# A change to a kernel

A Trainium2 kernel in raw Bass. Each change is traced through the code before it is run; then its result is given, and at the end why.

## The inputs

From the reference program:

~~~python
D_MODEL = 1024
BATCH = 1
SEQ = 256
DEPTH = 4
N_MIXERS = 3
EPS = 1e-6
SB_HEAD_DIM = 64
SB_HEADS = D_MODEL // SB_HEAD_DIM
Q_BLOCK = 128
CHUNK = 128
SG_WIDTH = D_MODEL
SG_GROUPS = 8
SG_HEAD_DIM = SG_WIDTH // SG_GROUPS
SSM_GROUP = 16
SSM_GROUPS = D_MODEL // SSM_GROUP
SSM_STATE = 64
DT_MIN = 1e-3
DT_MAX = 1e-1
D_FF = 2816
CONV_K = 3
N_A = (DEPTH + 2) // 3
N_B = (DEPTH + 1) // 3
N_C = DEPTH // 3
DEPTH_2 = 1
GRID_W = 64
CTX_LEN = 256
ROPE_THETA = 10000.0
V_HEAD_DIM = 128
QK_NOPE_DIM = 128
QK_ROPE_DIM = 64
Q_LORA_RANK = 256
KV_LORA_RANK = 256
MLA_HEADS = D_MODEL // (2 * V_HEAD_DIM)
MLA_WIDTH = MLA_HEADS * V_HEAD_DIM
QK_HEAD_DIM = QK_NOPE_DIM + QK_ROPE_DIM
HGRN_KEY_DIM = 128
HGRN_VAL_DIM = 128
HGRN_HEADS = D_MODEL // (2 * HGRN_VAL_DIM)
HGRN_WIDTH = HGRN_HEADS * HGRN_KEY_DIM
CHUNK_2 = 64
MIX_WIDTH = MLA_WIDTH + HGRN_HEADS * HGRN_VAL_DIM
IN_COLS = sum(IN_SIZES)
D_FF_2 = -(-8 * D_MODEL // (3 * 256)) * 256
_drawn_inputs = setup_inputs
def setup_inputs(seed=0):
    out = dict(first_inputs(seed))
    for name, value in second_inputs(seed + 1).items():
        if name != "x":
            out[name + "_2"] = value
    return out
def setup_inputs(seed=0):
    import zlib
    import numpy as np
    out = dict(_drawn_inputs(seed))
    spreads = {}
    factors = {'sg_norm_g': 2.915,
     'ssm_lam_re': 8.0,
     'ssm_log_dt': 2.725,
     'ssm_b_re': 3.581,
     'ssm_b_im': 3.573,
     'ssm_c_re': 3.613,
     'ssm_c_im': 3.474,
     'ffn_conv_b': 4.426,
     'ctx_2': 4.007,
     'g_norm_mix_2': 3.686,
     'g_norm_ffn_2': 3.736,
     'g_q_norm_2': 8.0,
     'w_uq_2': 2.977,
     'g_kv_norm_2': 8.0,
     'lb_fwd_2': 7.446,
     'lb_bwd_2': 8.0,
     'g_hgrn_norm_2': 8.0}
    for name, (base, spread) in spreads.items():
        noise = np.random.default_rng([zlib.crc32(name.encode()), seed]).standard_normal(out[name].shape)
        drawn = base * np.exp(spread * noise) if base else spread * noise
        out[name] = __import__('jax').numpy.asarray(drawn.astype(out[name].dtype))
    for name, factor in factors.items():
        out[name] = (out[name] * factor).astype(out[name].dtype)
    return out
~~~

## The kernel

This version passes the check below. Parts that the changes do not touch are left out, as marked.

~~~python
from contextlib import ExitStack
import numpy as np
import concourse.bass as bass
from concourse import mybir
F32 = mybir.dt.float32
R32 = mybir.dt.float32r
BF16 = mybir.dt.bfloat16
ALU = mybir.AluOpType
ACT = mybir.ActivationFunctionType
AX = mybir.AxisListType
P = 128
T = 256
D = 1024
KT = D // P
EPS = 1e-6
UNIT = 2048
RING = 3
# ... lines 18 to 23 left out
STARTS = [sum(n for _, n in PLAN[:i]) for i in range(len(PLAN) + 1)]
# ... lines 25 to 28 left out
BEHIND_FFN = 2, 4, 6
# ... lines 30 to 38 left out
def parts(n, cut, late=False):
# ... lines 40 to 43 left out
def quarters(d):
    first, second, whole = slice(0, CH // 2), slice(CH // 2, CH), slice(0, CH)
    return ((first, whole), (second, second)) if d == 0 else ((first, first), (second, whole))
# ... lines 47 to 58 left out
CI, CNU, CNO, CON, CMK, CTR, CRT, CTB, CRO = 0, 128, 256, 384, 512, 640, 768, 832, 896
NCST = 960
QHEADS = 4
NOPE, ROPE = 128, 64
CH = 64
IN0 = STARTS[13]
RAW_USED = IN0 + 6,
ITEMS, OUT0 = IN0 + 8, IN0 + 14
class Tally:
    def __init__(self):
        self.u = 0
        self.s = 0
        self.pp = 0
        self.norm = 0
        self.op = 0
        self.up = 0
        self.hid = 0
        self.acc = 0
        self.att = 0
        self.xn = 0
        self.normed = 0
        self.wide = 0
        self.free = 0
        self.rows = 0, 3
        self.bank = 0
def program(nc, wst, mst, crow, vec, cst, xin, sgw, sgb, sbc, ctxin, ropes, out):
    with ExitStack() as ctx:
        def sb(name, shape, dt=F32):
            return ctx.enter_context(nc.sbuf_tensor(name, shape, dt))
        def sem(name):
            return ctx.enter_context(nc.semaphore(name))
        raw = sb("raw", [P, RING, UNIT])
        whi = sb("whi", [P, RING, UNIT], R32)
        wlo = sb("wlo", [P, RING, UNIT], R32)
        XH = sb("XH", [P, KT, 2 * T], R32)
        XL = sb("XL", [P, KT, 2 * T], R32)
        HH = sb("HH", [P, 2, T], R32)
        HL = sb("HL", [P, 2, T], R32)
        def halves(h, turned):
            k = 2 * (h - FT // 2 + 2)
            return (XH[:, k:k + 2, T:2 * T], XL[:, k:k + 2, T:2 * T]) if turned and k >= 0 else (HH[:, :, :], HL[:, :, :])
        def up_unit(u0, j, turned):
            return u0 + j if j < 2 else u0 + 2 + 3 * (j // 2 - 1) + j % 2 - (turned and j >= FT - 2)
        def down_unit(u0, h, turned):
            return u0 + 4 + 3 * h + (2 if turned and h == FT // 2 - 3 else -2 if h == FT // 2 - 1 else 0)
        XT = sb("XT", [P, KT, T])
        AR = sb("AR", [P, 20480])
# ... lines 106 to 113 left out
        PS = ctx.enter_context(nc.psum_tensor("PS", [P, 8, 512], F32))
# ... lines 115 to 189 left out
        QU = (IN0 + 6 - sum(n for _, n in MODS)) % RING
# ... lines 191 to 224 left out
        names = ["const_in", "vec_in", "x_in", "sg_in", "s5_in", "w_hi", "w_lo", "w_used", "pp_taken",
                 "sq_ready", "norm_sum", "rms_ready", "rstd_ready", "xn_ready", "op_hi", "op_lo", "conv0",
                 "conv1", "silu_ready", "hid_ready", "hh_ready", "hl_ready", "x_in2", "gain_in", "square", "square_sum", "col_sum", "rmsc_ready",
                 "rcol_ready", "diag_ready", "row_sum", "rstd_row", "conv2", "gu_ready", "y_out", "acc_taken", "acc_ready", "setup",
# ... lines 229 to 240 left out
        S = {n: sem(n) for n in names}
# ... lines 242 to 244 left out
        def _(sp):
# ... lines 246 to 275 left out
            def late(n):
# ... lines 277 to 279 left out
                elif n == 8:
                    sp.wait_ge(S["acc_taken"], 12)
                    sp.wait_ge(S["col_sum"], 7)
                elif n > 9 or n < 8:
# ... lines 284 to 292 left out
            cuts = [RING, ATT0 + 7, ATT0 + 15] + sorted([m + RING for m, _ in MODS] + [m + n + RING for m, n in MODS])\
                + [ATT1 + 7, ATT1 + 15, IN0 + RING, UNITS + 1]
# ... lines 295 to 306 left out
        def _(act):
            t = Tally()
            def split_hi(s, it=None):
                u, r = unit_of(s), s % RING
                step = 0 if it is None else it
                act.wait_ge(w_loaded[u % RING], 16 * (u // RING + 1) + 16 * step)
                if s >= RING:
                    act.wait_ge(S["w_used"], unit_of(s - RING) + 1 + RING * step)
                act.activation(whi[:, r, :], raw[:, u % RING, :], ACT.Copy).then_inc(S["w_hi"], 1)
            def ahead(u):
                while t.s < limit(u) and t.s <= split_index(u) + 2:
                    split_hi(t.s)
# ... lines 319 to 362 left out
            def scales():
                ahead(t.u)
                act.wait_ge(S["col_sum"], t.free + 1)
                act.activation(RMSC, PS[:, 6, 0:2], ACT.Sqrt, bias=vcol("eps", 0), scale=1.0 / D)\
                    .then_inc(S["rmsc_ready"], 1)
                t.free += 1
                if t.free == 8:
# ... lines 370 to 384 left out
            def residual(i=None, beside=None):
                ahead(t.u)
                def ready(mp):
# ... lines 388 to 391 left out
                    act.wait_ge(S["pp_taken"], t.pp + 1)
# ... lines 393 to 398 left out
            def ffn(layer, conv=True, aside=None, tail=None, then=None):
                u0, q0, up0, hid0 = t.u, t.pp, t.up, t.hid
                turned = not (conv and layer == 3)
                def up(j, it=None, beside=None):
                    k = 0 if it is None else it
                    u = up_unit(u0, j, turned)
                    if conv:
                        act.wait_ge(S["pp_taken"], q0 + j + 1 + 2 * k)
# ... lines 407 to 412 left out
                        if beside is not None:
                            split_hi(beside)
# ... lines 415 to 420 left out
                def hidden(h, it=None):
                    k = 0 if it is None else it
                    act.wait_ge(S["hid_ready"] if conv else S["pp_taken"], (up0 if conv else q0) + 2 * h + 2 + 2 * k)
# ... lines 424 to 436 left out
                for p, (b, e) in enumerate(parts(n - 1, aside, layer == 3)):
# ... lines 438 to 441 left out
                    if e > b:
                        with act.Fori(0, e - b) as it:
                            for j in range(2):
                                split_hi(s1 + 3 * b + j, it)
                                up(2 + 2 * b + j, it)
                            split_hi(s1 + 3 * b + 2, it)
                            hidden(1 + b, it)
                if turned:
                    s1 += 3 * (n - 2)
                    for h in (n - 1, n):
                        for j in range(2):
                            split_hi(s1 + 2 * (h - n + 1) + j)
                            up(2 * h + j, beside=s1 + 4 if conv and h == n and j else None)
                        hidden(h)
                    if not conv:
                        split_hi(s1 + 4)
                    split_hi(s1 + 5)
                else:
                    s1 += 3 * (n - 1)
                    for j in range(2):
                        split_hi(s1 + j)
                        up(2 * n + j)
                    hidden(n)
                    split_hi(s1 + 2)
# ... lines 466 to 488 left out
            def attention(i):
# ... lines 490 to 496 left out
                act.wait_ge(S["rcol_ready"], t.free)
                act.wait_ge(S["pp_taken"], t.pp)
# ... lines 499 to 504 left out
                for n in range(4):
# ... lines 506 to 514 left out
                    a.then_inc(S["pp_taken"], 1)
# ... lines 516 to 532 left out
            def gating(i):
                scales()
                act.wait_ge(S["rcol_ready"], t.free)
                for n in range(4):
# ... lines 537 to 541 left out
                    a.then_inc(S["pp_taken"], 1)
# ... lines 543 to 555 left out
                for n in range(4):
                    if n == 2:
                        ahead(t.u + 1)
                    act.wait_ge(S["pp_taken"], t.pp + 1)
# ... lines 560 to 589 left out
            def state_space(i):
# ... lines 591 to 603 left out
                for b in range(4):
# ... lines 605 to 615 left out
                    if b == 2:
                        for _ in range(2):
                            split_hi(t.s)
# ... lines 619 to 632 left out
            def last_mixer():
                def wide(n):
                    return 4 + 2 * (n % 2)
                def taken(dst, src, **kw):
                    act.activation(dst, src, ACT.Copy, **kw).then_inc(S["wide_taken"], 1)
                    t.wide += 1
# ... lines 639 to 644 left out
                for i, (c, n) in enumerate(((CKV, 512), (CQ, T))):
                    step()
                    b = wide(t.wide)
# ... lines 648 to 651 left out
                    act.wait_ge(S["wide_taken"], t.wide)
# ... lines 653 to 657 left out
                def gates(d, i):
                    step()
                    b = wide(t.wide)
# ... lines 661 to 663 left out
                    t.wide += 1
# ... lines 665 to 718 left out
                taken(KPE[0:64], PS[0:64, wide(t.wide), :])
# ... lines 720 to 724 left out
                for i in range(4):
# ... lines 726 to 729 left out
                    b = wide(t.wide)
# ... lines 731 to 734 left out
                split_hi(t.s)
# ... lines 736 to 738 left out
                for i in range(9):
                    if i < 8:
                        item(i)
                    if i % 2 == 0 and i:
# ... lines 743 to 745 left out
                        taken(dst[:, 2 * (n % 2):2 * (n % 2) + 2, :],
                              PS[:, wide(t.wide), :].rearrange("p (a b) -> p a b", a=2))
                        split_hi(t.s)
# ... lines 749 to 754 left out
                for i in range(2):
                    used(t.u)
                    t.u += 1
                    b = wide(t.wide)
                    taken(HV[:, :, 256 * i:256 * i + 256], PS[:, b:b + 2, :].rearrange("p a (c f) -> p (a c) f", c=2))
                    if i == 0:
                        act.wait_ge(S["wide_taken"], t.wide - 1)
                        act.activation(HG, HG, ACT.Silu).then_inc(S["hg_ready"], 1)
                        split_hi(t.s)
# ... lines 764 to 784 left out
                act.wait_ge(S["h_out"], 1)
                for b in range(2):
                    act.activation(W2[:, 512 * b:512 * b + 512], PS[:, b, :], ACT.Square).then_inc(S["h_sq"], 1)
                for b in range(2):
                    act.wait_ge(S["h_sum"], b + 1)
                    act.activation(W3[:, 512 * b:512 * b + 512], PS[:, 2 + b, :], ACT.Sqrt, bias=vcol("eps", 0),
                                   scale=1.0 / P).then_inc(S["h_rms"], 1)
                for b in range(2):
                    act.wait_ge(S["h_y"], 3 + b)
                    act.activation(XH[:, 4 + 2 * b:6 + 2 * b, 0:T],
                                   W1[:, 512 * b:512 * b + 512].rearrange("p (h t) -> p h t", h=2), ACT.Copy)\
                        .then_inc(S["op_hi"], 1)
                t.op += 3
                act.preload_act_table_set("natural_log_exp_and_others")
                residual()
            act.wait_ge(S["gain_in"], 16)
            act.wait_ge(S["x_in"], 16)
            for k in range(KT):
                if k == 4:
                    split_hi(0)
# ... lines 805 to 810 stand in the diff
            act.dma_start(CROW, crow).then_inc(S["c_in"], 16)
            act.wait_ge(S["vec_in"], 16)
            act.activation(DT, DT, ACT.Exp).then_inc(S["s5_dt"], 1)
            attention(1)
            ffn(0, then=2)
            act.dma_start(GW, sgw).then_inc(S["sg_in"], 16)
            act.dma_start(GB, sgb).then_inc(S["sg_in"], 16)
            gating(3)
            act.dma_start(SBC, sbc).then_inc(S["s5_in"], 16)
            ffn(1, then=4)
            state_space(5)
            ffn(2, then=6)
            act.dma_start(CROW, crow).then_inc(S["c_in"], 16)
            attention(7)
            act.dma_start(CT, ctxin).then_inc(S["ctx_in"], 16)
            act.dma_start(RP[0:64], ropes).then_inc(S["ctx_in"], 16)
            ffn(3, aside=lambda p: context_high(p - 1) if p else None)
            t.op += KT
            norm_twice()
            last_mixer()
# ... lines 831 to 834 left out
        def _(dve):
            t = Tally()
            def split_lo(s, it=None):
                u, r = unit_of(s), s % RING
                step = 0 if it is None else it
                dve.wait_ge(S["w_hi"], s + 1 + RING * step)
                dve.tensor_tensor(wlo[:, r, :], raw[:, u % RING, :], whi[:, r, :].bitcast(F32), ALU.subtract)\
                    .then_inc(S["w_lo"], 1)
            def ahead(u):
                while t.s < limit(u) and t.s <= split_index(u) + 2:
                    split_lo(t.s)
# ... lines 846 to 848 left out
            def low(dst, src, hi, n):
                dve.wait_ge(S["op_hi"], n)
                dve.tensor_tensor(dst, src, hi.bitcast(F32), ALU.subtract).then_inc(S["op_lo"], 1)
# ... lines 852 to 854 left out
            def norm(g, src=XT, shift=None, at=0):
                rstd()
                for k in range(KT + 1):
# ... lines 858 to 860 left out
                    if k >= 1:
# ... lines 862 to 864 left out
                        else:
                            dve.wait_ge(S["op_hi"], t.op + k)
                            sh = MODV[:, shift[0] + m, shift[1]:shift[1] + 1]
                            dve.scalar_tensor_tensor(XL[:, m, at:at + T], XN[:, m, :], sh,
                                                     XH[:, m, at:at + T].bitcast(F32), ALU.add, ALU.subtract)\
                                .then_inc(S["op_lo"], 1)
                t.op += KT
            def fresh_low(i, k):
                dve.wait_ge(S["op_hi"], t.op + k + 1)
                dve.scalar_tensor_tensor(XL[:, k, 0:T], XT[:, k, :], vcol("norm_g", i * KT + k),
                                         XH[:, k, 0:T].bitcast(F32), ALU.mult, ALU.subtract).then_inc(S["op_lo"], 1)
            def scales(beside=None):
                ahead(t.u)
                dve.wait_ge(S["rmsc_ready"], t.free + 1)
                dve.reciprocal(RCOL, RMSC).then_inc(S["rcol_ready"], 1)
                dve.wait_ge(S["rcol_ready"], t.free + 1)
# ... lines 881 to 883 left out
                if t.free == 7:
# ... lines 885 to 888 left out
                dve.wait_ge(S["row_sum"], t.free + 1)
                dve.tensor_copy(RSTD, PS[:, 6, T:2 * T]).then_inc(S["rstd_row"], 1)
                dve.wait_ge(S["rstd_row"], t.free + 1)
                t.free += 1
                if t.free == 8:
# ... lines 894 to 897 left out
            def scaled(dst, scale=1.0):
                used(t.u)
                dve.scalar_tensor_tensor(dst, PS[:, 4 + t.pp % 2, :].rearrange("p (a b) -> p a b", a=2), scale,
                                         RSTD.unsqueeze(1).broadcast_to([P, 2, T]), ALU.mult, ALU.mult)\
                    .then_inc(S["pp_taken"], 1)
# ... lines 903 to 909 left out
            def norm_twice():
# ... lines 911 to 923 left out
                for k in range(KT + 1):
# ... lines 925 to 927 left out
                    if k >= 1:
                        m = k - 1
                        dve.wait_ge(S["op_hi"], t.op + k)
                        dve.scalar_tensor_tensor(XL[:, m, 0:T], XN[:, m, :], MODV[:, m, 0:1], XH[:, m, 0:T].bitcast(F32),
                                                 ALU.add, ALU.subtract).then_inc(S["op_lo"], 1)
# ... lines 933 to 985 left out
            def context_operand(p):
# ... lines 987 to 993 left out
                for k in (2 * p - 2, 2 * p - 1) if p else ():
                    dve.wait_ge(S["op_hi"], t.op + k + 1)
                    dve.scalar_tensor_tensor(XL[:, k, T:2 * T], XN[:, k, :], MODV[:, k, 1:2],
                                             XH[:, k, T:2 * T].bitcast(F32), ALU.add, ALU.subtract).then_inc(S["op_lo"], 1)
            def mod_gain(i, s):
                return lambda k: MODG[:, i, k, s:s + 1]
            def residual(i):
                ahead(t.u - 1)
                for mp in range(4):
                    used(t.u)
                    x = XT[:, 2 * mp:2 * mp + 2, :]
                    dve.tensor_tensor(x, PS[:, 4 + t.pp % 2, :].rearrange("p (a b) -> p a b", a=2), x, ALU.add)\
                        .then_inc(S["pp_taken"], 1)
# ... lines 1007 to 1012 left out
            def ffn(layer, conv=True, aside=None, then=None):
                u0, q0, up0, hid0 = t.u, t.pp, t.up, t.hid
                turned = not (conv and layer == 3)
                def take(j, it=None):
# ... lines 1017 to 1020 left out
                    dve.tensor_tensor(UA[:, j % 2], bank, RSTD.unsqueeze(1).broadcast_to([P, 2, T]), ALU.mult)\
                        .then_inc(S["pp_taken"], 1)
                def up(j, it=None):
# ... lines 1024 to 1041 left out
                    else:
# ... lines 1043 to 1045 left out
                        dve.tensor_tensor(HID[:, j % 2, :], bank[:, 0, :], SG[:, j % 2, :], ALU.mult)\
                            .then_inc(S["pp_taken"], 1)
# ... lines 1048 to 1063 left out
                for p, (b, e) in enumerate(parts(n - 1, aside, layer == 3)):
# ... lines 1065 to 1068 left out
                    if e > b:
                        with dve.Fori(0, e - b) as it:
                            for j in range(2):
                                if conv:
                                    take(2 + 2 * b + j, it)
                                split_lo(s1 + 3 * b + j, it)
                                up(2 + 2 * b + j, it)
                            split_lo(s1 + 3 * b + 2, it)
                            hidden(1 + b, it)
                if turned:
                    s1 += 3 * (n - 2)
                    for h in (n - 1, n):
                        for j in range(2):
                            if conv:
                                take(2 * h + j)
                            split_lo(s1 + 2 * (h - n + 1) + j)
                            up(2 * h + j)
                        if conv and h == n:
                            split_lo(s1 + 4)
                        hidden(h)
                    if not conv:
                        split_lo(s1 + 4)
                    split_lo(s1 + 5)
                else:
                    s1 += 3 * (n - 1)
                    for j in range(2):
                        if conv:
                            take(2 * n + j)
                        split_lo(s1 + j)
                        up(2 * n + j)
                    hidden(n)
                    split_lo(s1 + 2)
# ... lines 1101 to 1198 left out
            def matrices(p):
# ... lines 1200 to 1208 left out
                first = C2D[0] if p < 4 else C2D[1]
                dve.tensor_tensor(first, b16(c0), v0, ALU.mult)
                link(dve.tensor_tensor(BT, b16(c1), v1, ALU.mult))
                if p < 3:
                    for g in range(2):
                        r = slice(64 * g, 64 * g + 64)
                        ins = dve.tensor_tensor(XB[0][p - 1][r, :, 16 * g:16 * g + 16], first[r], BT[r], op)
                    link(ins)
                elif p == 3:
                    link(dve.tensor_tensor(first, first, BT, op))
                else:
                    dve.tensor_tensor(first, first, BT, op).then_inc(S["s5_mats"], 1)
            def gating(i):
# ... lines 1222 to 1234 left out
                dve.wait_ge(S["pp_taken"], t.pp)
# ... lines 1236 to 1295 left out
            def state_space(i):
# ... lines 1297 to 1362 left out
                dve.wait_ge(S["pp_taken"], t.pp)
# ... lines 1364 to 1371 left out
                split_lo(t.s)
# ... lines 1373 to 1379 left out
                for j in range(KT):
# ... lines 1381 to 1386 left out
                    dve.tensor_tensor(CA[:, j % 2, 0, :], PS[:, 4 + t.pp % 2, 0:T], SG[:, j % 2, :], ALU.mult)\
                        .then_inc(S["pp_taken"], 1)
                    dve.wait_ge(S["pp_taken"], t.pp + 1)
# ... lines 1390 to 1397 left out
            def last_mixer():
# ... lines 1399 to 1440 left out
                def context_sums(d, part):
# ... lines 1442 to 1444 left out
                    for h in (2 * part, 2 * part + 1):
                        for half in range(2):
                            lo = P * ((1 - half) if d == 0 else half)
                            first = lo + P - 1 if d == 0 else lo
                            before = first + 1 if d == 0 else first - 1
# ... lines 1450 to 1520 left out
                for i in range(10):
# ... lines 1522 to 1531 left out
                    if i == 2 or i % 2 and i > 1:
                        split_lo(t.s)
# ... lines 1534 to 1552 left out
                split_lo(t.s)
# ... lines 1554 to 1562 left out
                def masked(d):
                    a4 = PS[:, 2 + 2 * d:4 + 2 * d, :].rearrange("p b (h q) -> p b h q", h=4)
                    for e in (1 - d, d):
# ... lines 1566 to 1569 left out
                        for rows, cols in quarters(d):
                            rr = slice(r.start + rows.start, r.start + rows.stop)
                            cc = slice(r.start + cols.start, r.start + cols.stop)
                            ins = dve.tensor_tensor(
                                ATS[d][rr, :, :, cc], a4[rr, :, :, cc],
                                mask[rows, cols].unsqueeze(1).unsqueeze(1).broadcast_to([CH // 2, 2, 4, cols.stop - cols.start]),
# ... lines 1576 to 1589 left out
                ins.then_inc(S["op_lo"], 1)
# ... lines 1591 to 1604 left out
                    dve.wait_ge(S["h_y"], 3 + b)
                    low(XL[:, 4 + 2 * b:6 + 2 * b, 0:T],
                        W1[:, 512 * b:512 * b + 512].rearrange("p (h t) -> p h t", h=2),
                        XH[:, 4 + 2 * b:6 + 2 * b, 0:T], t.op + 2 + b)
                t.op += 3
                for mp in range(4):
                    ahead(t.u)
                    used(t.u)
                    for m in (2 * mp, 2 * mp + 1):
                        b = PS[:, 4 + t.pp % 2, (m % 2) * T:(m % 2 + 1) * T]
                        ins = dve.scalar_tensor_tensor(XT[:, m, :], b, MODV[:, 2 * KT + m, 0:1], XT[:, m, :],
                                                       ALU.mult, ALU.add)
                    ins.then_inc(S["pp_taken"], 1)
                    t.u += 1
                    t.pp += 1
            dve.memset(ZB[:, :], 0.0).then_inc(S["setup"], 1)
            dve.wait_ge(S["gain_in"], 16)
            for k in range(KT):
                if k == 4:
                    split_lo(0)
# ... lines 1625 to 1630 stand in the diff
            dve.wait_ge(S["vec_in"], 16)
            link(dve.tensor_scalar(LR, LR, -1e-4, None, ALU.min))
            link(dve.tensor_tensor(DEN, LR, LR, ALU.mult))
            link(dve.tensor_tensor(DENI, LI, LI, ALU.mult))
            link(dve.tensor_tensor(DEN, DEN, DENI, ALU.add))
            dve.reciprocal(DEN, DEN).then_inc(S["s5_den"], 1)
            attention(1)
            ffn(0, then=2)
            gating(3)
            ffn(1, aside=matrices, then=4)
            state_space(5)
            ffn(2, then=6)
            attention(7)
            gains_twice()
            ffn(3, aside=lambda p: context_operand(p - 1) if p else None)
            t.op += KT
            norm_twice()
            last_mixer()
            norm(mod_gain(1, 0), XT, (3 * KT, 0))
            ffn(0, conv=False)
            norm_stream("g_final")
        @block.tensor
        def _(pe):
            t = Tally()
            def product(dst, stat, mov, first, last, **kw):
                (sh, sl), (mh, ml) = stat, mov
                pe.matmul(dst, sh, mh, start=first, stop=False, **kw)
                pe.matmul(dst, sh, ml, start=False, stop=False, **kw)
                return pe.matmul(dst, sl, mh, start=False, stop=last, **kw)
            def w(slot, a, b):
                return whi[:, slot, a:b], wlo[:, slot, a:b]
            def x(k, a=0, b=T):
                return XH[:, k, a:b], XL[:, k, a:b]
# ... lines 1664 to 1671 left out
            def modulation_turned(n, bank):
                pe.wait_ge(S["mod_rows"], n + 1)
                rows = ident.rearrange("p (q r) -> p q r", r=32)[:, :, 0:2]
                for c in range(4):
                    mm = pe.matmul(PS[:, bank, 8 * c:8 * c + 8], MROW[:, c * P:(c + 1) * P], rows,
                                   start=True, stop=True)
                mm.then_inc(S["mod_sum"], 1)
            def fresh_bank():
                if t.pp >= 2:
                    pe.wait_ge(S["pp_taken"], t.pp - 1)
                t.pp += 1
                return 4 + (t.pp - 1) % 2
            def operand(first, k, per=1):
                if first and k % per == 0:
                    pe.wait_ge(S["op_lo"], t.op + k // per + 1)
            def unit_ready(u):
                pe.wait_ge(S["w_lo"], split_index(u) + 1)
                return split_index(u) % RING
            def first_unit(b):
                kw = dict(skip_group_check=True)
                pe.wait_ge(S["setup"], 1)
                pe.matmul(PS[:, b, :], ZB[:, 0:P], ZB[:, :], start=True, stop=False, **kw)
                pe.wait_ge(S["w_hi"], 1)
                for ks in (range(4), range(4, KT)):
                    for part, ready in ((XH, "op_hi"), (XL, "op_lo")):
                        for k in ks:
                            pe.wait_ge(S[ready], k + 1)
                            for m in range(2):
                                pe.matmul(PS[:, b, m * T:(m + 1) * T], whi[:, 0, k * 256 + m * P:k * 256 + m * P + P],
                                          part[:, k, 0:T], start=False, stop=False, **kw)
                pe.wait_ge(S["w_lo"], 1)
                for k in range(KT):
                    for m in range(2):
# ... lines 1705 to 1712 stand in the diff
                if t.u == 0:
                    first_unit(b)
                    return
                slot = unit_ready(t.u)
                if first and scales == 0:
                    for k in range(KT):
                        operand(True, k, per)
                        for m in range(2):
                            mm = product(PS[:, b, m * T:(m + 1) * T], w(slot, k * 256 + m * P, k * 256 + m * P + P),
                                         x(k, at, at + T), k == 0 and m == 0, k == KT - 1, skip_group_check=True)
                    mm.then_inc(S["w_used"], 1)
                    scale_sums(0, 1, 3)
                    t.u += 1
                    return
                for m in range(2):
                    for k in range(KT):
                        operand(first and m == 0, k, per)
                        mm = product(PS[:, b, m * T:(m + 1) * T], w(slot, k * 256 + m * P, k * 256 + m * P + P),
                                     x(k, at, at + T), k == 0, k == KT - 1)
                        scale_sums(scales, m, k)
                mm.then_inc(S["w_used"], 1)
                t.u += 1
            def tokens(first=False, scales=None):
                b = fresh_bank()
                slot = unit_ready(t.u)
                if first:
                    for k in range(KT):
                        operand(True, k)
                        for c in range(2):
                            mm = product(PS[:, b, c * 256:(c + 1) * 256], x(k, c * P, (c + 1) * P),
                                         w(slot, k * 256, (k + 1) * 256), k == 0 and c == 0, k == KT - 1,
                                         skip_group_check=True)
                    mm.then_inc(S["w_used"], 1)
                    scale_sums(0, 1, 3)
                    t.u += 1
                    return
                for c in range(2):
                    for k in range(KT):
                        operand(first and c == 0, k)
                        mm = product(PS[:, b, c * 256:(c + 1) * 256], x(k, c * P, (c + 1) * P),
                                     w(slot, k * 256, (k + 1) * 256), k == 0, k == KT - 1)
                        scale_sums(scales, c, k)
# ... lines 1755 to 1762 stand in the diff
                    for c in range(2):
                        for i in tiles:
                            mm = pe.matmul(PS[:, 6, c:c + 1], SQ[:, i, c * P:(c + 1) * P], ones[:, 0:1],
                                           start=(i == 0), stop=(i == tiles[-1]))
                    mm.then_inc(S["col_sum"], 1)
                if (unit, m, k) == (1, *t.rows):
                    pe.wait_ge(S["diag_ready"], t.free + 1)
                    for c in range(2):
                        mm = pe.matmul(PS[:, 6, T + c * P:T + (c + 1) * P], ones, DG[:, c * P:(c + 1) * P],
                                       start=True, stop=True)
                    mm.then_inc(S["row_sum"], 1)
                    t.free += 1
                if (unit, m, k, t.free) == (1, 1, 5, 8):
                    pe.wait_ge(S["ctx_diag"], 1)
                    for c in range(2):
                        mm = pe.matmul(PS[:, 6, c * P:(c + 1) * P], ones, DG[:, c * P:(c + 1) * P], start=True, stop=True)
                    mm.then_inc(S["ctx_row"], 1)
            def sums(mp):
                pe.wait_ge(S["sq_ready"], 4 * t.norm + mp + 1)
                for k in (2 * mp, 2 * mp + 1):
                    mm = pe.matmul(PS[:, 6, 0:T], ones, SQ[:, k, :], start=(k == 0), stop=(k == KT - 1))
# ... lines 1784 to 1789 stand in the diff
                for mp in range(4):
                    pe.wait_ge(S["sq_ready"], 4 * t.norm + mp + 1)
                    for k in (2 * mp, 2 * mp + 1):
                        for c in range(2):
                            mm = pe.matmul(PS[:, 6, c:4:2], SQ[:, k, c * P:(c + 1) * P], GG[:, k, :],
# ... lines 1795 to 1800 stand in the diff
                        mm = pe.matmul(row[:, c * P:(c + 1) * P], ones, dg[:, c * P:(c + 1) * P], start=True, stop=True, **kw)
                    mm.then_inc(S["row_twice"], 1)
            def begin(ks, per, at):
                if ks[0] == 0:
                    t.bank = fresh_bank()
                slot = unit_ready(t.u)
                for m in range(2):
                    for k in ks:
                        operand(m == 0, k, per)
                        mm = product(PS[:, t.bank, m * T:(m + 1) * T], w(slot, k * 256 + m * P, k * 256 + m * P + P),
                                     x(k, at, at + T), k == 0 and m == 0, k == KT - 1, skip_group_check=True)
                if ks[-1] == KT - 1:
                    mm.then_inc(S["w_used"], 1)
                    t.u += 1
            def residual(per, begun=0):
                for mp in range(begun, 4):
                    if mp == 0 and per == 2:
                        begin(range(6), per, T)
                        begin(range(6, KT), per, T)
                    else:
                        features(mp == 0, per, T)
                t.op += KT // per
            def ffn(aside=None, free=True, then=True, turned=True):
                u0, q0, hid0 = t.u, t.pp, t.hid
                def up(j, it=None):
                    k = 0 if it is None else it
                    u = up_unit(u0, j, turned)
                    if q0 + j >= 2:
                        pe.wait_ge(S["pp_taken"], q0 + j - 1 + 2 * k)
                    pe.wait_ge(S["w_lo"], split_index(u) + 1 + 3 * k)
                    slot = split_index(u) % RING
                    if j == 0 and not free:
                        bank = PS[:, 4 + q0 % 2, :]
                        for kt in range(KT):
                            operand(True, kt)
                            for m in range(2):
                                mm = product(bank[:, m * T:(m + 1) * T], w(slot, kt * 256 + m * P, kt * 256 + m * P + P),
# ... lines 1838 to 1840 left out
                    for m in range(2):
                        for kt in range(KT):
                            operand(it is None and j == 0 and m == 0, kt)
                            mm = product(PS[:, 4 + (q0 + j) % 2, m * T:(m + 1) * T],
                                         w(slot, kt * 256 + m * P, kt * 256 + m * P + P),
                                         x(kt), kt == 0, kt == KT - 1)
                            if free and it is None:
                                scale_sums(j, m, kt)
                    mm.then_inc(S["w_used"], 1)
                def down(h, it=None, last=False):
# ... lines 1851 to 1857 left out
                    slot = split_index(u) % RING
                    for m in range(KT):
                        for i in range(2):
                            mm = product(PS[:, m // 2, (m % 2) * T:(m % 2 + 1) * T],
                                         w(slot, i * D + m * P, i * D + m * P + P),
# ... lines 1863 to 1892 left out
            def attention():
# ... lines 1894 to 1898 left out
                def scores(p):
                    r = p % 3
                    if p == 2:
                        pe.wait_ge(S["pp_taken"], pp)
# ... lines 1903 to 1908 left out
                    for first, last, queries in ((0, P, slice(0, T)), (P, T, slice(P, T))):
                        for i in range(2):
                            rows = slice(64 * i, 64 * i + 64)
                            o = 2 * first
                            mm = pe.matmul(PS[:, 2 * r + i, o:o + T - first], QK[rows, KT + p, first:last],
                                           QK[rows, p, queries], start=False, stop=True, **kw)
                    mm.then_inc(S["sc_ready"], 1)
                for n in range(4):
# ... lines 1917 to 1919 left out
                    tokens()
                t.op += KT
                for p in range(10):
# ... lines 1923 to 1936 left out
                    if p >= 2:
                        h = p - 2
                        pe.wait_ge(S["wb_ready"], n0 + h + 1)
                        if h >= 2:
                            pe.wait_ge(S["op_lo"], t.op + h - 1)
# ... lines 1942 to 1948 left out
                t.att += 8
                begin(range(4, KT), 1, T)
                residual(1, 1)
            def gating():
                for n in range(4):
                    tokens(n == 0, scales=n)
                for n in range(2):
                    features()
                pe.wait_ge(S["gvn_ready"], 2)
                pe.wait_ge(S["gtril"], 8)
                for g in range(8):
                    for c in range(2):
                        o = (g % 2) * T + c * P
                        mm = pe.matmul(PS[:, g // 2, o:o + P], GV[:, c, g * P:(g + 1) * P], GW[:, g, :],
                                       start=True, stop=True)
                    if g % 2:
                        mm.then_inc(S["mix_ready"], 1)
                for n in range(2):
                    features()
                t.op += KT
# ... lines 1969 to 1976 stand in the diff
                    return 4 + 2 * ((t.wide - 1) % 2)
# ... lines 1978 to 1984 stand in the diff
                                             x(k, blk * P, (blk + 1) * P), w(slot, k * 256, (k + 1) * 256),
                                             k == 0, k == KT - 1)
                    else:
                        n = 2 * T if kind == "both" else T
# ... lines 1989 to 1995 stand in the diff
                    t.u += 1
                def csum(i, n):
                    pe.wait_ge(S["csq"], i + 1)
                    for k in range(2):
                        mm = pe.matmul(PS[:, i, 0:n], ones, CSQ[:, k, 0:n], start=(k == 0), stop=(k == 1))
                    mm.then_inc(S["csum"], 1)
                unit("both", True)
                t.op += KT
                unit("one")
                csum(0, 512)
                unit("both")
                csum(1, T)
                unit("both")
                for i in range(2):
                    unit("both")
                b = pair()
                slot = unit_ready(t.u)
                for k in range(KT):
                    mm = product(PS[0:64, b, :], w(slot, 64 * k, 64 * k + 64), x(k, 0, 512), k == 0, k == KT - 1)
# ... lines 2015 to 2018 left out
                for h in range(QHEADS):
                    for part, rows in ((0, P), (1, 64)):
                        for k in range(2):
                            c = 512 + 768 * k + (P * h if part == 0 else 512 + 64 * h)
                            mm = pe.matmul(PS[0:rows, 2 * part + h // 2, (h % 2) * T:(h % 2 + 1) * T],
                                           rw[:, c:c + rows], CQ[:, k, :], start=(k == 0), stop=(k == 1))
                mm.then_inc(S["w_used"], 1)
                t.u += 1
                slot = unit_ready(t.u)
                pe.wait_ge(S["cnormed"], 6)
                swap = CST[0:64, CRO:CRO + 64]
                for i in range(4):
                    b = pair()
                    for j in range(2):
                        for k in range(2):
                            if i < 2:
                                h = 2 * i + j
                                mm = product(PS[:, b + j, :],
                                             w(slot, D * k + P * h, D * k + P * h + P), (CKH[k], CKL[k]), k == 0, k == 1)
                            else:
                                blk = 2 * (i - 2) + j
                                cols = slice(P * blk, P * blk + P)
                                mm = product(PS[:, b + j, :], (CKH[k][:, cols], CKL[k][:, cols]),
                                             w(slot, D * k + 512, D * k + D), k == 0, k == 1)
# ... lines 2043 to 2080 left out
                for i in range(10):
                    item(i)
                    if i < 8:
                        if i % 2 == 0:
                            b = pair()
                            slot = unit_ready(t.u)
                        for k in range(KT):
                            m = i % 2
                            mm = product(PS[:, b, m * T:(m + 1) * T], w(slot, k * 256 + m * P, k * 256 + m * P + P), x(k),
# ... lines 2090 to 2093 left out
                unit("tokens")
# ... lines 2095 to 2102 left out
                unit("tokens")
                def start_states():
                    kwt = W1, W2
                    pe.wait_ge(S["wide_taken"], t.wide)
# ... lines 2107 to 2115 left out
                def scores(d):
                    pe.wait_ge(S["qk_ready"], d + 1)
                    for c in range(4):
                        e = 64 * (c % 2)
                        for h in range(4):
                            for rows, cols in quarters(d):
                                mm = pe.matmul(
                                    PS[e + rows.start:e + rows.stop, 2 + 2 * d + c // 2,
                                       h * P + e + cols.start:h * P + e + cols.stop],
                                    KA[d][:, h, CH * c + rows.start:CH * c + rows.stop],
# ... lines 2126 to 2134 left out
                def from_state(d, blk, first=False, last=False):
                    for h in range(4):
                        mm = pe.matmul(out(h, blk), ST[:, d, h, :], EQ[d][:, h, P * blk:P * blk + P],
                                       start=first and h % 2 == 0, stop=last, **kw)
# ... lines 2139 to 2147 left out
                for d in range(2):
                    pe.wait_ge(S["s_ready"], d + 1)
                    pe.wait_ge(S["kd_ready"], d + 1)
                    from_state(d, d, first=d == 0)
# ... lines 2152 to 2173 left out
                pe.wait_ge(S["op_lo"], t.op + 1)
                for part in range(2):
                    for n in range(2):
                        b = 4 + (t.pp + n) % 2
                        slot = unit_ready(t.u + n)
                        for k in range(4 * part, 4 * part + 4):
                            if part and n == 0 and k % 2 == 0:
                                pe.wait_ge(S["op_lo"], t.op + k // 2)
                            for m in range(2):
                                mm = product(PS[:, b, m * T:(m + 1) * T], w(slot, k * 256 + m * P, k * 256 + m * P + P),
# ... lines 2184 to 2215 left out
            def state_space():
                def inputs(b):
                    if b:
                        pe.wait_ge(S["bu_mult"], 2 * b)
                    for kk in range(2):
                        k = 2 * b + kk
                        for ri in range(2):
                            o = 256 * ri + 128 * kk
                            for ph in range(2):
                                for q in range(4):
                                    rows = slice(32 * q, 32 * q + 32)
                                    mm = pe.matmul(PS[:, q, o:o + 128], BX[1 - ph][ri][rows, k, :], U5[rows, k, ph:T:2],
# ... lines 2228 to 2273 left out
                pe.wait_ge(S["pp_taken"], t.pp - 2)
# ... lines 2275 to 2277 left out
                pe.wait_ge(S["pp_taken"], t.pp)
# ... lines 2279 to 2285 left out
                        own_pair(s // 2)
                    if s % 2 == 0 and s < 6:
                        inputs(s // 2 + 1)
                    outputs(s)
                pe.wait_ge(S["gelu5"], 3)
                begin(range(6), 2, T)
                begin(range(6, KT), 2, T)
                for mp in range(4):
                    if mp:
                        features(at=T)
                    if mp == 0:
                        modulation_turned(0, 7)
                    features(at=T)
                t.op += 4
            attention()
            ffn()
            gating()
            ffn()
            state_space()
            ffn()
# ... lines 2306 to 2311 stand in the diff
        @block.gpsimd
        def _(pool):
            links = [0]
            def link(ins):
                links[0] += 1
                ins.then_inc(S["s5_step"], 1)
                pool.wait_ge(S["s5_step"], links[0])
            def discretize():
                pool.wait_ge(S["col_sum"], 4)
                def b64(v):
                    return v.unsqueeze(2).broadcast_to([P, 32, 64])
                def b16(v):
                    return v.unsqueeze(2).broadcast_to([P, 32, 16])
                pool.wait_ge(S["s5_dt"], 1)
                pool.wait_ge(S["s5_den"], 1)
                pool.memset(AR[:, B0:B0 + 2048], 0.0)
                link(pool.tensor_tensor(Z5, DT, LR, ALU.mult))
                link(pool.tensor_scalar(Z5, Z5, -87.0, 1.0 / 256, ALU.max, ALU.mult))
                link(pool.tensor_scalar(E5, Z5, 1.0 / 7, 1.0, ALU.mult, ALU.add))
                for n in range(6, 1, -1):
# ... lines 2332 to 2383 left out
            def square_sums(n):
                last = 2 if n in BEHIND_FFN else 3
# ... lines 2386 to 2418 left out
def kernel(**inputs):
# ... lines 2420 to 2438 left out
    rows = lambda w: w.reshape(-1, P, w.shape[1]).transpose(1, 0, 2).reshape(P, -1)
# ... lines 2440 to 2442 left out
    stream += [col(256, 256), col(0, 256), col(2112, 512), col(2624, 512),
               _np.concatenate([rows(win[:, 512:576]), rows(uq)], axis=1)[None], rows(ukv)[None],
# ... lines 2445 to 2491 left out
    args = [nc.dram_tensor(k, v.shape, _mybir.dt.from_np(v.dtype), kind="ExternalInput").ap()
            for k, v in arrays.items()]
    args.append(nc.dram_tensor("y_out", (P, KT, T), _mybir.dt.float32, kind="ExternalOutput").ap())
# ... lines 2495 to 2498 left out
~~~

## The check

Each version is built for the chip and then run in the instruction-level simulator with its race detector on. The run must end, and the outputs must be finite and agree with the reference within bounds. A version can fail by a data race, a semaphore race, a deadlock, NaN or inf, wrong values, a read of memory that it has not written, or a refusal by the build. The simulator fills memory that was never written with NaN and refuses most reads of bytes that still belong to an earlier tile.

## Change 1, to the kernel above

~~~diff
--- before.py
+++ after.py
@@ -805,6 +805,8 @@
                     t.s += 1
                     act.wait_ge(S["x_in2"], 16)
                 act.activation(XH[:, k, 0:T], XT[:, k, :], ACT.Identity, scale=vcol("norm_g", k)).then_inc(S["op_hi"], 1)
+            split_hi(1)
+            t.s += 1
             for mp in range(4):
                 act.activation(SQ[:, 2 * mp:2 * mp + 2, :], XT[:, 2 * mp:2 * mp + 2, :], ACT.Square).then_inc(S["square"], 1)
             t.op += KT
@@ -1625,6 +1627,8 @@
                     t.s += 1
                 fresh_low(0, k)
             t.op += KT
+            split_lo(1)
+            t.s += 1
             dve.wait_ge(S["const_in"], 16)
             dve.tensor_copy(IDB[:, :], ident).then_inc(S["setup"], 1)
             dve.tensor_copy(MKB[:, :], CST[:, CMK:CMK + P]).then_inc(S["setup"], 1)
@@ -1705,8 +1709,6 @@
                         mm = pe.matmul(PS[:, b, m * T:(m + 1) * T], wlo[:, 0, k * 256 + m * P:k * 256 + m * P + P],
                                        XH[:, k, 0:T], start=False, stop=k == KT - 1, **kw)
                 mm.then_inc(S["w_used"], 1)
-                pe.wait_ge(S["setup"], 3)
-                scale_sums(0, 1, 3)
                 t.u += 1
             def features(first=False, per=1, at=0, scales=None):
                 b = fresh_bank()
@@ -1755,8 +1757,10 @@
                 mm.then_inc(S["w_used"], 1)
                 t.u += 1
             def scale_sums(unit, m, k):
-                if (unit, m, k) == (0, 1, 3):
-                    tiles, t.rows = ((0, 1, 6, 7), (1, 3)) if t.free in BEHIND_FFN else ((0, 1), (0, 3))
+                if (unit, m, k) == ((0, 1, 3) if t.free else (1, 0, KT - 1)):
+                    tiles, t.rows = ((0, 1, 6, 7), (1, 3)) if t.free in BEHIND_FFN else ((0, 1), (0, 3) if t.free else (1, 5))
+                    if t.free == 0:
+                        pe.wait_ge(S["setup"], 3)
                     pe.wait_ge(S["square_sum"], t.free + 1)
                     if t.free in BEHIND_FFN:
                         pe.wait_ge(S["square"], 4 * t.free + 4)
@@ -1784,6 +1788,14 @@
                 if mp == 3:
                     mm.then_inc(S["norm_sum"], 1)
                     t.norm += 1
+            def context_first(m):
+                if m == 0:
+                    pe.wait_ge(S["pp_taken"], t.pp)
+                    pe.wait_ge(S["op_lo"], t.op)
+                slot = unit_ready(IN0)
+                for k in range(KT):
+                    product(PS[:, 4 + m, T:2 * T], w(slot, k * 256 + m * P, k * 256 + m * P + P), x(k, T, 2 * T),
+                            k == 0, k == KT - 1)
             def sums_twice():
                 kw = dict(skip_group_check=True)
                 pe.wait_ge(S["gains2"], 1)
@@ -1795,6 +1807,7 @@
                                            start=(k == 0 and c == 0), stop=(k == KT - 1), **kw)
                 mm.then_inc(S["norm_sum"], 1)
                 t.norm += 1
+                context_first(1)
                 for n, (dg, row) in enumerate(((DG, PS[:, 6, T:2 * T]), (DG1, PS[:, 7, 0:T]))):
                     pe.wait_ge(S["row_diag"], n + 1)
                     for c in range(2):
@@ -1969,8 +1982,6 @@
                 residual(2)
             def last_mixer():
                 def pair():
-                    if t.wide == 0:
-                        pe.wait_ge(S["pp_taken"], t.pp)
                     if t.wide >= 2:
                         pe.wait_ge(S["wide_taken"], t.wide - 1)
                     t.wide += 1
@@ -1978,7 +1989,13 @@
                 def unit(kind, first=False):
                     b = pair()
                     slot = unit_ready(t.u)
-                    if kind == "tokens":
+                    if first:
+                        for k in range(KT):
+                            operand(True, k)
+                            for m in range(2):
+                                mm = product(PS[:, b + m, 0:T], w(slot, k * 256 + m * P, k * 256 + m * P + P), x(k),
+                                             k == 0, k == KT - 1)
+                    elif kind == "tokens":
                         for blk in range(4):
                             for k in range(KT):
                                 mm = product(PS[:, b + blk // 2, (blk % 2) * 256:(blk % 2) * 256 + 256],
@@ -1989,7 +2006,6 @@
                         for m in range(2):
                             dst = PS[:, b + m, :] if kind == "both" else PS[:, b, m * T:(m + 1) * T]
                             for k in range(KT):
-                                operand(first and m == 0, k)
                                 mm = product(dst, w(slot, k * 256 + m * P, k * 256 + m * P + P), x(k, 0, n),
                                              k == 0, k == KT - 1)
                     mm.then_inc(S["w_used"], 1)
@@ -2306,6 +2322,7 @@
             attention()
             ffn(turned=False)
             t.op += KT
+            context_first(0)
             sums_twice()
             last_mixer()
             ffn(free=False, then=False)
~~~

### Trace

1. The hunks in order.
 - Scalar, start: `split_hi(1)` and `t.s += 1` after the XH loop, before the squares. Touches `whi[:,1]`, `raw[:,1]`, `w_hi`.
 - Vector, start: `split_lo(1)` and `t.s += 1` after `fresh_low`, before the IDB/MKB copies. Touches `wlo[:,1]`, `w_lo`.
 - `first_unit`: drops the wait `setup >= 3` and the call `scale_sums(0, 1, 3)`.
 - `scale_sums`: for `t.free == 0` the column sums move to (1, 0, 7), the row sums to (1, 1, 5), with the `setup` wait inside.
 - New `context_first(m)`: writes `PS[:, 4+m, T:2T]` from unit IN0 and XH/XL columns T:2T.
 - `sums_twice`: calls `context_first(1)` between the sums and the row sums.
 - `pair`: drops the `pp_taken` wait at `t.wide == 0`.
 - `unit`: `first` now writes only `PS[:, b+m, 0:T]`; the `operand` call leaves the other branch.
 - Main: `context_first(0)` before `sums_twice()`.

2. Start-up splits. `split_hi(1)` waits on `w_loaded[u % RING]` at 16 and writes slot 1, `s < RING`, so no `w_used` wait. `split_lo(1)` waits `w_hi >= 2`. Scalar issues split 0 inside its loop at k == 4 with `t.s += 1`, so the count after split 1 is 2. The order of s on each queue stays 0, 1, 2. Does `ahead(u)` repeat split 1? It runs while `t.s <= split_index(u)+2` from `t.s`, now 2, so no repeat. If slots 0 to 2 hold units 0 to 2, `unit_of(1)` is 1. DMA loads of raw wait on something in left-out lines, but units 0 to 2 fill the ring initially without a reuse wait, as `cuts` begins at RING.

3. Is a circular wait made at start-up? Scalar: split 1 needs only DMA of unit 1. Vector's split needs `w_hi >= 2`, which follows XH k = 0..7 on Scalar. Vector's `fresh_low` before it needs only `op_hi`. Then IDB and MKB copies raise `setup` to 3. Tensor's `first_unit` needs `setup >= 1`, `w_hi >= 1`, `w_lo >= 1` and, for each k, `op_hi` and `op_lo` at k + 1. Nothing in front of these needs Tensor. No cycle.

4. The moved sums. `attention` at Tensor opens in left-out lines 1894 to 1898 and a loop `for n in range(4)` whose lines 1917 to 1919 are left out, then `tokens()`. Does unit 1 pass `scales=1`? The earlier row-sum trigger was (1, *t.rows) = (1, 0, 3) with `t.free` 0, so some call must already reach `scale_sums(1, ...)` in the passing code, or `row_sum` would never rise and Vector's `dve.wait_ge(S["row_sum"], t.free + 1)` would hang. In `features`, the call is `scale_sums(scales, m, k)` for all m and k, in order m outer, k inner. Sequence now: (1,0,7) does the columns and sets `t.rows = (1, 5)`; then (1,1,5) does the rows. Parsing `((0, 1), (0, 3) if t.free else (1, 5))` gives the pair (0,1), and (1,5): correct.

5. Does `t.rows` at (1,0,3) fire early? Initial `t.rows` is `(0, 3)`. On Tensor, `Tally` starts with `rows = 0, 3`, so at unit 1, m 0, k 3 the test `(unit, m, k) == (1, *t.rows)` compares (1,0,3) with (1,0,3): true. That point comes before (1,0,7). Then the block executes `pe.wait_ge(S["diag_ready"], t.free + 1)`, that is `diag_ready >= 1`, and only after it could Tensor send the column sums that raise `col_sum`. Can `diag_ready` reach 1 without `col_sum`? Scalar's `scales` waits `col_sum >= t.free + 1` before writing RMSC; Vector waits `rmsc_ready`, then makes RCOL and, in lines 881 to 883, the diagonal. So `diag_ready` depends on `col_sum`.

6. Could the trigger be missed because the unit 1 call does not go through k = 3? Is `rows` set elsewhere before? The printed assignments to `t.rows` are the class default and the one in `scale_sums`. In the old code the default was harmless, because (0,1,3) set it first with the value (0,3). In the new code the `first_unit` call is gone and unit 0 returns early from `features` through `first_unit(b); return`. The class line `self.rows = 0, 3` is printed and not in the diff.

7. What does line order give within one `scale_sums` call at (1,0,3)? The first `if` compares (1,0,3) with (1,0,7) since `t.free` is 0: false. The second compares with (1,0,3): true. The `pe.wait_ge(diag_ready, 1)` is put in Tensor's queue during the trace of the program. The matmuls follow, reading DG, then `t.free += 1`, so at (1,0,7) `t.free` is 1 and the first `if` now tests against (0,1,3): false. The column sums of set 0 are never issued. Tensor halts at `diag_ready >= 1`.

8. Can another issuer raise `diag_ready` or `col_sum`? The only printed increments of `col_sum` are in `scale_sums`. Pool's `discretize` waits `col_sum >= 4` and the sync queue waits `col_sum >= 7`; both only read. Where `diag_ready` is raised is left out (Vector lines 881 to 883), but Vector reaches it only after `rmsc_ready >= 1`, and RMSC's `then_inc(S["rmsc_ready"], 1)` stands behind Scalar's `col_sum >= 1`. Whether `attention`'s second unit passes k = 3 at m = 0 rests on the left-out lines 1894 to 1898; the old row sums needed exactly that call (1, 0, 3), so it is made.

9. `context_first`: banks 4 and 5, columns T:2T. It waits `pp_taken >= t.pp`, so the banks are free, and `op_lo >= t.op` after `t.op += KT`, which covers XL and, by the low's own wait on `op_hi`, XH for the context. Unit IN0 is held through `unit_ready(IN0)`, without `w_used`; the later `unit("both", True)` uses the same unit and increments it.

10. Context banks kept? The first `pair()` returns 4, so m writes banks 4 and 5, left half, while the right half holds finished sums. `first` clears the bank's bits by `start` at k == 0, not the data, as the Trainium skill's PSUM page says; the right halves are complete by then, and no further accumulation follows. `context_first(1)` runs before that, in queue order, in bank 5. This closes. Row sums use bank 6 and bank 7, away from both.

11. Weighing. The context hunks close. The fault is met at the second unit of the first mixer: the default `rows = (0, 3)` fires the row-sum block ahead of the column sums, and Tensor waits on `diag_ready`, which depends on the `col_sum` that Tensor would issue only later. This holds on every schedule. The remaining uncertainty is whether left-out code alters `t.rows`, for instance in `attention` lines 1894 to 1898 or the unprinted parts before it. The forecast is a hang.

Verdict before the run: it deadlocks (chance of passing: 12 in 100).

### Result

The version deadlocked.

~~~text
DeadlockException: Deadlock detected!
simulate(): machine quiescent with 46 timeline(s) still parked — deadlock:
  core 0 I-14356: parked on SemWait { wait: SyncWait { sync_type: semaphore, id: 124, ant_name: Some("square"), wait_mode: sem_ge_imm, wait_value: Some(6), wait_reg: None }, receive_overhead_ns: 35 }
  core 0 I-2328: parked on SemWait { wait: SyncWait { sync_type: semaphore, id: 127, ant_name: Some("rmsc_ready"), wait_mode: sem_ge_imm, wait_value: Some(1), wait_reg: None }, receive_overhead_ns: 7 }
  core 0 I-430: parked on SemWait { wait: SyncWait { sync_type: semaphore, id: 126, ant_name: Some("col_sum"), wait_mode: sem_ge_imm, wait_value: Some(1), wait_reg: None }, receive_overhead_ns: 8 }
  core 0 I-5202: parked on SemWait { wait: SyncWait { sync_type: semaphore, id: 129, ant_name: Some("diag_ready"), wait_mode: sem_ge_imm, wait_value: Some(1), wait_reg: None }, receive_overhead_ns: 29 }
[cut]
~~~

## Trying a fix

Step 5 found this fault. I-5202 waits for `diag_ready` at 1, set by the initial `self.rows = 0, 3`; I-430 waits for `col_sum` at 1 and I-2328 for `rmsc_ready` at 1. The initial pair must name the new row point, (1, 5).

~~~diff
--- before.py
+++ after.py
@@ -80,5 +80,5 @@
         self.wide = 0
         self.free = 0
-        self.rows = 0, 3
+        self.rows = 1, 5
         self.bank = 0
 def program(nc, wst, mst, crow, vec, cst, xin, sgw, sgb, sbc, ctxin, ropes, out):
~~~

With `rows` at (1, 5), nothing fires at (1, 0, 3). The column sums go out at (1, 0, 7) and the row sums at (1, 1, 5), before the third unit needs a freed bank. Later norms set `t.rows` themselves. The remaining risk is a fault hidden so far: `context_first(0)` waits for the split of `IN0` before `sums_twice`, and whether Scalar and Vector issue that split early enough likely rests on left-out lines. Chance of passing: 84 in 100.

The patched version passed the check.

The pass confirms that moving the initial pair to (1, 5) is enough; the patched version was not run on a chip. The patch cures the fault and adds no wait. It gives up no part of the change: the early splits, the later sums and `context_first` stay. The forecast's doubt about the split of `IN0` rested on left-out lines, and the pass bears out that it comes in time. No hunk was tested alone.

## Why change 1 failed

The rule comes from the code: a wait whose increment depends on a later or missing instruction of the same in-order queue cannot end. Before the change, `first_unit` called `scale_sums(0, 1, 3)`, which issued the column sums and set `t.rows` before any row test read it, so the default did no harm. A chip would hang too, since the Trainium skill's page on debugging hangs names unsatisfiable semaphore waits as a cause; not run.

The trace in hindsight. The forecast was right, by the right cause. Step 5 decided it, with step 7 adding that the column sums of set 0 drop out. Step 4 is false where it says "Sequence now: (1,0,7) does the columns": the row block fires first, as step 5 then corrects. Step 1's summary, which puts the row sums of set 0 at (1, 1, 5), holds the same slip. Two links rested on left-out lines: that the second unit of `attention` passes `scales` as 1, and that `diag_ready` follows `rcol_ready`. The parked waits fit both. The deadlock and the pass of the patched version, which changes only the default, also settle the doubt in step 11 about left-out code resetting `t.rows`. No second fault showed.

To carry over. When the first call that sets a piece of trace-time state is moved later, evaluate every test that reads that state with its initial value, at each call before the new setting point.
